# A change to a kernel

A Trainium2 kernel in raw Bass. Each change is traced through the code before it is run; then its result is given, and at the end why.

## The inputs

From the reference program:

~~~python
D_MODEL = 1024
BATCH = 1
SEQ = 256
DEPTH = 2
HEAD_DIM = 64
N_Q_HEADS = 8
N_KV_HEADS = 2
GQA_GROUP = N_Q_HEADS // N_KV_HEADS
WINDOW = 128
ROPE_THETA = 10000.0
RET_HEADS = 4
RET_QK_DIM = 128
RET_V_DIM = 2 * RET_QK_DIM
RET_CHUNK = 128
RET_THETA = 10000.0
D_FF = 4 * D_MODEL
EPS = 1e-6
ATT_Q = N_Q_HEADS * HEAD_DIM
ATT_KV = N_KV_HEADS * HEAD_DIM
RET_QK = RET_HEADS * RET_QK_DIM
RET_V = RET_HEADS * RET_V_DIM
SPLIT_SIZES = (ATT_Q, ATT_KV, ATT_KV, RET_QK, RET_QK, RET_V, RET_V, D_MODEL, D_MODEL)
W_IN = sum(SPLIT_SIZES)
SPLIT_POINTS = tuple(int(v) for v in np.cumsum(SPLIT_SIZES)[:-1])
ATT_WIDTH = D_MODEL // 2
HEAD_DIM_2 = 128
ATT_HEADS = ATT_WIDTH // HEAD_DIM_2
ROT_DIM = HEAD_DIM_2 // 4
ROPE_THETA_2 = 500000.0
MOBA_BLOCK = 256
MOBA_TOPK = 3
Q_CHUNK = 128
POOL_WIDTH = D_MODEL // 2
POOL_WINDOWS = (2, 4, 8, 16)
POOL_GROUPS = len(POOL_WINDOWS)
POOL_GROUP_W = POOL_WIDTH // POOL_GROUPS
EVEN_IN = 4 * ATT_WIDTH + 2 * POOL_WIDTH
S5_STATE = 64
def setup_inputs(seed=0):
    out = dict(first_inputs(seed))
    for name, value in second_inputs(seed + 1).items():
        if name != "x":
            out[name + "_2"] = value
    return out
def setup_inputs(seed=0):
    import zlib
    import numpy as np
    out = dict(_drawn_inputs(seed))
    spreads = {}
    factors = {'o_lam_re_2': 8.0,
     'o_b_re_2': 2.979,
     'o_b_im_2': 3.315,
     'o_c_re_2': 2.919,
     'o_c_im_2': 3.127,
     'o_glu_b_2': 8.0,
     'o_ln_b_2': 8.0}
    for name, (base, spread) in spreads.items():
        noise = np.random.default_rng([zlib.crc32(name.encode()), seed]).standard_normal(out[name].shape)
        drawn = base * np.exp(spread * noise) if base else spread * noise
        out[name] = jnp.asarray(drawn.astype(out[name].dtype))
    for name, factor in factors.items():
        out[name] = (out[name] * factor).astype(out[name].dtype)
    return out
~~~

## The kernel

This version passes the check below. Parts that the changes do not touch are left out, as marked.

~~~python
from contextlib import ExitStack
import concourse.bass as bass
import numpy as np
from concourse import mybir
F32 = mybir.dt.float32
F32R = mybir.dt.float32r
ALU = mybir.AluOpType
ACT = mybir.ActivationFunctionType
AX_X = mybir.AxisListType.X
P = 128
D = 1024
SEQ = 256
# ... lines 13 to 37 left out
CONV_K = 31
HALF = 4
TAPS = 4
TAP_ROWS = 32
TAP_GROUPS = -(-CONV_K // TAPS)
CONV_SPAN = (TAP_GROUPS - 1) * TAPS + SEQ
# ... lines 44 to 127 left out
    before = np.where(part[None, :] > part[:, None], 0.0, NEG)
# ... lines 129 to 146 left out
def build_program(nc, ins, consts, where, out):
    ctx = ExitStack()
    with ctx:
# ... lines 150 to 187 left out
        arena = sb("arena", [P, STACK_AT + 4 * HALF * CONV_SPAN])
        vec = sb("vec", [P, V_COLS])
        conv_w = sb("conv_w", [P, TAP_GROUPS * channels])
# ... lines 191 to 373 left out
        lo_ready = sem("lo_ready")
# ... lines 375 to 792 left out
        def _(pe):
# ... lines 794 to 1008 left out
            def turn_rows(src, ready, need, groups=((0,), (1,), (2, 3)), tiles=range(T)):
                for banks in groups:
# ... lines 1011 to 1307 left out
                last.then_inc(scores2_done, 1)
            features_out(E_USE + 4, E_PIECE + 8, 2, hT_hi, hT_lo)
            def pool_products():
                pe.wait_ge(pool_mean, 1)
                pe.wait_ge(poolw_landed, 16)
                for j in range(HALF):
                    last = pe.matmul(bank[:, (2, 5)[j // 2], (j % 2) * SEQ:(j % 2 + 1) * SEQ], pool_w[:, j, :], pool_m[:, j, :],
                                     start=True, stop=True)
                    if j % 2:
                        last.then_inc(pool_done, 1)
            def values2():
                pe.wait_ge(probs2T_ready, 2)
                for hd in range(ATT2_HEADS):
                    dst = TURN[hd // 2][:, (hd % 2) * SEQ:(hd % 2 + 1) * SEQ]
                    v_at = slice(hd * P, (hd + 1) * P)
                    pe.matmul(dst[:, 0:P], zv[:, 0, v_at], probs2T[:, hd, 0:P], start=True, stop=True)
                    pe.matmul(dst[:, P:SEQ], zv[:, 0, v_at], probs2T[:, hd, P:2 * P], start=True, stop=False)
                    last = pe.matmul(dst[:, P:SEQ], zv[:, 1, v_at], probs2T[:, hd, 2 * P:3 * P], start=False, stop=True)
                    if hd % 2:
                        last.then_inc(pv2_done, 1)
            features_out(E_USE + 5, E_PIECE + 10, 2, hT_hi, hT_lo, after={(0, 1): pool_products, (1, 2): values2})
            tokens_out(E_OUT_USE, E_OUT_PIECE, 2, uT_hi, uT_lo, halves=(1, 0), rows_ready=(2, 4))
            for t in range(T):
                out_ready(E_OUT_USE + 1, t)
                for i in range(2):
                    p = E_OUT_PIECE + 2 + i
                    piece_ready(p)
                    s = p % SPLIT_RING
                    k0, at = (1 - i) * KP, slice(t * P, (t + 1) * P)
                    parts = [(OUT[t], uT_hi[:, k0 + kk, at], uT_lo[:, k0 + kk, at], w_hi[:, s, kk, :], w_lo[:, s, kk, :], False)
                             for kk in range(KP)]
                    last = products(parts, i == 0, i == 1)
                    if t:
                        last.then_inc(piece_used, 1)
                if t == 0:
                    last.then_inc(out0_done, 1)
            odd_first(O_USE + SU, O_PIECE + 2 * SU)
            def turn_su():
                pe.wait_ge(s5_mats, 5)
                for b in range(2):
                    for j in (2 * b, 2 * b + 1):
                        for t in range(T):
                            if b == 0 and j == 0:
                                pe.wait_ge(out_free[t], O_USE + SU + 1)
                            c = (j % 2) * SEQ + t * P
                            last = pe.transpose(SU_T[b][:, c:c + P], su_rows[:, t, j * P:(j + 1) * P], ident)
                    last.then_inc(su_turned, 1)
            def drive(j):
                if j:
                    pe.wait_ge(drive_read, j)
                if j % 2 == 0:
                    pe.wait_ge(su_ready, j // 2 + 1)
                for b in range(2):
                    for q in range(4):
                        rows_q = slice(32 * q, 32 * q + 32)
                        last = pe.matmul(bank[:, 4 + q, b * SEQ:(b + 1) * SEQ], b_mat[rows_q, b, j, :], su[rows_q, j, :],
                                         start=True, stop=True)
                last.then_inc(drive_done, 1)
            def outputs(j):
                pe.wait_ge(states_ready, j + 1)
                if j == HALF - 1:
                    pe.wait_ge(last_turned, 2)
                if j:
                    pe.wait_ge(y_lo, j)
                parts = [(0, s5_x[j % 2][0]), (1, s5_o[1]), (2, s5_x[j % 2][1])]
                if j not in SUMMED:
                    parts.insert(2, (2, s5_o[0]))
                for i, (m, states) in enumerate(parts):
                    for q in range(4):
                        last = pe.matmul(bank[32 * q:32 * q + 32, 2, 0:SEQ], c_mat[:, m, j, 32 * q:32 * q + 32], states[:, q, :],
                                         start=(i == 0), stop=(i == len(parts) - 1))
                last.then_inc(y_done, 1)
            def convolve(j, groups=range(TAP_GROUPS)):
                if j == 0 and groups[0] == 0:
                    pe.wait_ge(stack_landed, 16 * 4 * TAPS)
                    pe.wait_ge(taps_ready, 4)
                if j % 2 == 0 and groups[0] == 0:
                    pe.wait_ge(out_free[j // 2], O_USE + GD + 1)
                for a in groups:
                    for q in range(4):
# ... lines 1388 to 1394 stand in the diff
                for kk in blocks:
                    rows_ready(kk)
                    for j in range(HALF):
                        at = slice(j * P, (j + 1) * P)
                        dst = banks[j // 2][:, (j % 2) * SEQ:(j % 2 + 1) * SEQ]
                        last = products([(dst, w_hi[:, s, kk, at], w_lo[:, s, kk, at], in_hi[:, kk, :], in_lo[:, kk, :], True)],
                                        first and kk == blocks[0] and j % 2 == 0, kk == KP - 1, shared=True)
                        if j == 1 and kk == KP - 1:
                            last.then_inc(out0_done, 1)
                if blocks[-1] == KP - 1:
                    last.then_inc(piece_used, 1)
            features_out(O_USE + CA, O_PIECE + 2 * CA, 2, hT_hi, hT_lo,
                         after={(0, 0): turn_su, (0, 2): lambda: drive(0)})
            features_out(O_USE + CB, O_PIECE + 2 * CB, 2, hT_hi, hT_lo,
                         after={(0, 0): lambda: drive(1)})
            features_out(O_USE + GC, O_PIECE + 2 * GC, 2, hT_hi, hT_lo,
                         after={(0, 0): lambda: drive(2), (0, 1): lambda: outputs(0)})
            features_out(O_USE + GD, O_PIECE + 2 * GD, 2, hT_hi, hT_lo,
# ... lines 1413 to 1422 stand in the diff
            piece_ready(GLU_PIECE)
            block_out(GLU_PIECE, (0,), GLU_BANKS, y_hi, uT_hi, True, y_rows)
            pe.wait_ge(conv_taken, 2)
            for t in range(T):
                for j in range(HALF):
                    last = pe.transpose(bank[:, 4 + t, j * P:(j + 1) * P], conv_out[:, j, t * P:(t + 1) * P], ident)
                last.then_inc(conv_turned, 1)
            block_out(GLU_PIECE, (1, 2), GLU_BANKS, y_hi, uT_hi, False, y_rows)
            piece_ready(GLU_PIECE + 1)
            block_out(GLU_PIECE + 1, (0,), OUT, y_hi, uT_hi, True, y_rows)
            outputs(3)
            block_out(GLU_PIECE + 1, (1,), OUT, y_hi, uT_hi, False, y_rows)
            pe.wait_ge(ln_done, T)
            for j in range(HALF):
                for t in range(T):
                    c = (j % 2) * SEQ + t * P
                    last = pe.transpose(bank[:, 4 + j // 2, c:c + P], conv_tok[:, t, j * P:(j + 1) * P], ident)
                if j % 2:
                    last.then_inc(ln_turned, 1)
            block_out(GLU_PIECE + 1, (2,), OUT, y_hi, uT_hi, False, y_rows)
            block_out(GLU_PIECE, (3,), GLU_BANKS, y_hi, uT_hi, False, y_rows)
            block_out(GLU_PIECE + 1, (3,), OUT, y_hi, uT_hi, False, y_rows)
            piece_ready(PW_PIECE)
            block_out(PW_PIECE, range(KP), PW_BANKS, hT_hi[:, HALF:KD, :], hT_lo[:, HALF:KD, :], True,
                      lambda kk: pe.wait_ge(cat_lo, 4 + kk // 2 + 1))
            def glu_read():
                for t in range(T):
                    pe.wait_ge(out_free[t], GLU_USE + 2)
            for c in range(2):
                tokens_out(O_OUT_USE + c, O_OUT_PIECE + 2 * c, 2, uT_hi, uT_lo, rows_ready=(4 + 2 + 2, 4 + 2 + 4),
                           banks_free=glu_read if c == 0 else None)
        @block.scalar
        def _(act):
            order = Order(act, act_order)
            copy = ACT.Copy
            def split(p):
                if p >= ALL_PIECES:
                    return
                n = AKV_WIDTH if p < DEPTH * PIECES and p % PIECES in (2 * AKV, 2 * AKV + 1) else COLS
                act.wait_ge(raw_landed[RAW_SLOTS[p]], 16 * raw_uses(p))
                if p >= SPLIT_RING:
                    act.wait_ge(piece_used, p - SPLIT_RING + 1)
                act.activation(w_hi[:, p % SPLIT_RING, :, 0:n], raw_at(p)[:, :, 0:n], copy).then_inc(hi_ready, 1)
            def step(p):
                split(p + AHEAD)
            def evacuate(n, dst, func=copy, scale=None, between=None, banks=OUT):
                for t in range(2):
                    if t and between is not None:
                        between()
                    whole(act, n, t)
                    d = dst(t)
                    act.activation(d, banks[t][:, 0:int(np.prod(d.shape[1:]))] if len(d.shape) == 2 else
                                   banks[t].rearrange("p (a b) -> p a b", b=d.shape[2]),
                                   func, scale=1.0 if scale is None else scale(t)).then_inc(out_free[t], 1)
            def squares(n, t, c):
                act.activation(h[:, t, c * COLS:(c + 1) * COLS], x[:, t, c * COLS:(c + 1) * COLS], ACT.Square, scale=D ** -0.5,
                               accum_out=ssq[:, n, t, c:c + 1]).then_inc(sq_done[t], 1)
            def turn_hi(ph, gain=None, scale=1.0, banks=range(4)):
                for i in banks:
                    act.wait_ge(turned, 4 * (ph - 1) + i + 1)
                    if gain is None:
                        last = act.activation(hT_hi[:, 2 * i:2 * i + 2, :], ROWS_T[i].rearrange("p (k t) -> p k t", k=2), copy, scale=scale)
                    else:
                        for k in (2 * i, 2 * i + 1):
                            last = act.activation(hT_hi[:, k, :], ROWS_T[i][:, (k % 2) * SEQ:(k % 2 + 1) * SEQ], copy,
                                                  scale=vec[:, gain + k:gain + k + 1])
                    last.then_inc(turned_hi, 1)
            def tile_hi(m, t):
                for i in range(2):
                    act.wait_ge(turned, tile_turns(m, t, i) - 4)
                    act.activation(hT_hi[:, KP * i:KP * i + KP, t * P:(t + 1) * P], TILE_T[t][i].rearrange("p (k t) -> p k t", k=KP), copy)\
                       .then_inc(turned_hi, 1)
            def first_rows(k):
                return act.activation(hT_hi[:, k, :], xT(k), copy, scale=first_gain[:, k:k + 1])
            act.wait_ge(first_landed, 16)
            act.activation(w_hi[:, 0, 0, :], first_w(0), copy).then_inc(first_hi, 1)
            act.wait_ge(second_landed, 16)
            act.activation(w_hi[:, 0, 1, :], first_w(1), copy).then_inc(first_hi, 1)
            act.activation(w_hi[:, 0, 2, :], first_w(2), copy).then_inc(first_hi, 1)
            act.wait_ge(raw_landed[0], 16)
# ... lines 1503 to 2633 left out
def stacked_taps(dw):
    rows = np.zeros((TAP_GROUPS * TAPS, dw.shape[2]), dw.dtype)
    rows[:CONV_K] = dw[0]
    rows = rows.reshape(TAP_GROUPS, TAPS, dw.shape[2] // TAP_ROWS, TAP_ROWS)
# ... lines 2638 to 2679 left out
~~~

## The check

Each version is built for the chip and then run in the instruction-level simulator with its race detector on. The run must end, and the outputs must be finite and agree with the reference within bounds. A version can fail by a data race, a semaphore race, a deadlock, NaN or inf, wrong values, a read of memory that it has not written, or a refusal by the build. The simulator fills memory that was never written with NaN and refuses most reads of bytes that still belong to an earlier tile. The race detector takes semaphore waits and drains, with what follows from them, as order. Queue order serves between TensorE's matmuls and transposes, except in the row-tile case below; on another engine it does not order a compute instruction's write after an earlier compute instruction's read, whatever the distance. It also counts as data races, when nothing orders them, two engines on one PSUM bank and 32-partition quadrant, reads included; two matmuls from different row tiles of one tiling mode into one bank and quadrant; and two Pool instructions in which different Q7 cores both read or both write the same 16 partitions, the cores being counted from each operand's start partition. A wait on an engine's compute instruction covers its earlier compute instructions. Most reads of SBUF or PSUM bytes last written under another tensor's name are refused, padding included.

## Change 1, to the kernel above

~~~diff
--- before.py
+++ after.py
@@ -1388,7 +1388,7 @@
                         last = pe.matmul(OUT[j // 2][32 * q:32 * q + 32, (j % 2) * SEQ:(j % 2 + 1) * SEQ], taps(a, 4 * j + q),
                                          conv_stack[:, j, q, TAPS * a:TAPS * a + SEQ], start=(a == 0), stop=(a == TAP_GROUPS - 1),
                                          skip_group_check=True)
-                if j % 2:
+                if j % 2 and groups[-1] == TAP_GROUPS - 1:
                     last.then_inc(conv_done, 1)
             def block_out(p, blocks, banks, in_hi, in_lo, first, rows_ready):
                 s = p % SPLIT_RING
@@ -1413,10 +1413,10 @@
                          after={(0, HALF - 1): lambda: drive(3), (1, 0): lambda: outputs(1)})
             convolve(0)
             convolve(1)
-            convolve(2, range(0, TAP_GROUPS - 1))
+            convolve(2)
+            convolve(3, range(0, 2))
             outputs(2)
-            convolve(2, range(TAP_GROUPS - 1, TAP_GROUPS))
-            convolve(3)
+            convolve(3, range(2, TAP_GROUPS))
             def y_rows(kk):
                 pe.wait_ge(y_lo, kk + 1)
             pe.wait_ge(drive_read, HALF)
~~~

### Trace

1. Hunks in order.
- Hunk 1: in `convolve`, the increment of `conv_done` now needs `groups[-1] == TAP_GROUPS - 1` besides odd `j`.
- Hunk 2: the calls become `convolve(2)`, `convolve(3, range(0, 2))`, `outputs(2)`, `convolve(3, range(2, TAP_GROUPS))`. These touch `OUT[1]`, bank 2, `conv_stack`, the taps, `c_mat`, and the semaphores `conv_done`, `y_done`, `states_ready`, `y_lo`, `out_free`.

2. Trips. `TAP_GROUPS = -(-31 // 4)` = 8, so a runs 0 to 7.
- Before, channel block 2 ran a = 0..6, then `outputs(2)`, then a = 7, then block 3 ran a = 0..7.
- After, block 2 runs 0..7, block 3 runs 0..1, then `outputs(2)`, then block 3 runs 2..7.
- Each (j, a) pair occurs once: 4 × 8 × 4 quadrants = 128 matmuls, as before.

3. Does `conv_done` keep its counts?
- `convolve(0)` and `convolve(2)` have even j and never increment.
- `convolve(1)` uses the default range, so `groups[-1]` is 7 and it increments to 1.
- `convolve(3, range(0, 2))` has `groups[-1]` = 1 and does not increment.
- `convolve(3, range(2, 8))` has `groups[-1]` = 7 and increments to 2 on its a = 7, q = 3 matmul.
- Under the old condition the first half would have incremented to 2 too early and the second half to 3. The new condition prevents exactly that. A range can be indexed with -1.

4. Do the written bits survive the new interleaving? Block 2 uses columns 0:256 of `OUT[1]`, block 3 columns 256:512, in the same four quadrants.
- The Trainium skill (PSUM page) says a first matmul with the start flag clears the bits of the whole bank in its quadrant, leaving data alone.
- At block 3, a = 0, q = 0, bits of quadrant 0 are cleared, including block 2's columns. Would a later block 2 matmul overwrite its sum? No: a = 7 of block 2 has already issued for all q, and matmuls complete in program order. The block 2 data remain.
- Block 3, a = 1 finds the bits set by a = 0 and adds. After `outputs(2)`, a = 2 has `start=False` and adds again.

5. Can `outputs(2)` clear block 3's open group?
- It starts in `bank[32 * q:32 * q + 32, 2, 0:SEQ]`, with i = 0 in each quadrant. That clears bank 2 only.
- The definition of `OUT` is left out. However, the unchanged version held block 2 open in `OUT[1]` over the same `outputs(2)`: were `OUT[1]` bank 2, a = 7 would have overwritten its partial sum and the values would be wrong. The two banks are therefore distinct, and the suspicion closes on that computation.

6. Are block 3's reads and PSUM writes early?
- The write to `OUT[1]` columns 256:512 follows `pe.wait_ge(out_free[j // 2], O_USE + GD + 1)`, executed in `convolve(2)` with j = 2 and `groups[0] == 0`. That is the evacuation of the whole bank, so j = 3 needs no wait of its own.
- `conv_stack[:, 3, ...]` and the taps are covered by j = 0's `pe.wait_ge(stack_landed, 16 * 4 * TAPS)`, which is 256 or sixteen full DMA counts, and `pe.wait_ge(taps_ready, 4)`. The writers are left out. The count of sixteen fits 4 quadrants × 4 taps, each over all four blocks. No later printed wait concerns taps or stack, and `outputs(2)` names only `states_ready` and `y_lo`.

7. Can a reader meet PE on `OUT[1]`? The reader of blocks 2 and 3 is left out; the signal for it is `conv_done` = 2, which still follows the last convolution matmul and covers earlier PE instructions. At `conv_done` = 1 only `OUT[0]` is complete, and PE touches `OUT[0]` again only in later blocks. No new bank conflict appears.

8. Deadlock?
- `outputs(2)` waits for `states_ready` 3 and `y_lo` 2. Before it now stand one more group of block 2 and two of block 3, none with an unmet wait: the new prefix has only the `out_free` wait that already stood there.
- `conv_done` = 2 came after `outputs(2)` before as well, so no signal moved behind a wait that it must feed. `y_done` = 3 is issued slightly later but is not made to depend on anything new.
- The next PE waits, `drive_read` at HALF, `piece_ready(GLU_PIECE)` and `y_rows`, keep their places.

9. Operands: the matmul shapes, 32-column output tiles and 256 columns are unchanged; each call covers the full `conv_stack` partitions, so there are no new row tiles. No allocation changes.

10. Forecast: no fault was found. The riskiest change is leaving block 3's group open across `outputs(2)` while it shares a bank with block 2. It closes because block 2 finishes first and only `start=(a == 0)` clears that bank; the count closes at `groups[-1] == TAP_GROUPS - 1`. The left-out tap writers are the remaining uncertainty. The version should pass.

Verdict before the run: it passes the check (chance of passing: 95 in 100).

### Result

The version passed the check.

## Why change 1 passed

A near version failed with a data race:

~~~text
RaceCondition: Single-core race (core 0)
WRITE(arena) without proper synchronization with prior op READ(arena) which is PE instruction #4838, but this WRITE is only synchronized with PE instructions through #4825. The current op is SDMA packets on HWDGE queue of SP (qSPDynamicHW) engines 0,1,2,3,4,5,6,7,8,9,10,11,12,13,14,15 (#311 on engine 0).
Prior Instruction I-6082 :  PE Matmult out=[dt.float32@bank_set+768:[[4096, 32], [1, 256]]] in=[dt.float32@arena_set+22996:[[24124, 128], [1, 256]], dt.float32@const_set+1576:[[2984, 128], [1, 32]]] start_tensor_calc=False stop_tensor_calc=False tile_size=(128, 32) tile_position=(0, 0) 
[cut]
~~~

From that version to this one:

~~~diff
--- before.py
+++ after.py
@@ -1389,5 +1389,5 @@
                                          conv_stack[:, j, q, TAPS * a:TAPS * a + SEQ], start=(a == 0), stop=(a == TAP_GROUPS - 1),
                                          skip_group_check=True)
-                if j % 2:
+                if j % 2 and groups[-1] == TAP_GROUPS - 1:
                     last.then_inc(conv_done, 1)
             def block_out(p, blocks, banks, in_hi, in_lo, first, rows_ready):
~~~

The riskiest place is the split of block 3, which calls `convolve` twice with odd j. `if j % 2 and groups[-1] == TAP_GROUPS - 1:` keeps it right: `range(0, 2)` ends at 1 and signals nothing, and `range(2, TAP_GROUPS)` ends at 7 and brings `conv_done` to 2 after the last read of `conv_stack`.

The near version has `if j % 2:`, so 2 is reached on a = 1, q = 3 of block 3. Its message fits that. `bank_set+768` is bank 1 (512) plus column 256, the half of `OUT[1]` for j = 3. `CONV_SPAN` is 28 + 256 = 284. The arena row of 24124 less 16 × 284 = 4544 gives a stack start of 19580; adding 12 × 284 = 3408 and 8 gives 22996, so a = 2, q = 0. PE #4838 is thus the first matmul after `outputs(2)`, and #4825 is likely the early signal, with 12 matmuls of `outputs(2)` between.

An SP DMA then writes arena, ordered only through #4825. Its wait is not printed; likely it is on `conv_done`. The rule, from the check, is that a wait on an engine's compute instruction covers its earlier compute instructions, not later ones.

On a chip. No chip run of this version is shown, and a pass in the simulator leaves that open.

The trace in hindsight. The forecast was right; step 3 decided it, by finding that the old condition would reach 2 too early and 3 later.
One detail of step 5 is false, though its conclusion stands: were `OUT[1]` bank 2, `outputs(2)` itself would have overwritten block 2's columns 0:256 and set their bits again, so a = 7 would have added to the result of `outputs(2)` and not overwritten a partial sum; the values would still be wrong.
Step 5 inferred that `OUT[1]` is not bank 2; the near message confirms it, since 768 lies in bank 1. Step 6 rested on left-out writers of the taps and stack, and its fit of sixteen DMAs was a guess; the pass settles that doubt for the simulator. Step 7 rested on a left-out reader and weighed only the bank. It did not mention that arena is written again by a DMA after the convolution, which is the access that raced in the near version.

To carry over. When a loop that signals at its end is split into several calls, count the signal per call, and check that the value that frees a buffer comes only after the last call's reads of it.
